# A change to a kernel

A Trainium2 kernel in Tile. Each change is traced through the code before it is run; then its result is given, and at the end why.

## The inputs

From the reference program:

~~~python
D_MODEL = 1024
BATCH = 1
SEQ = 512
DEPTH = 1
CONV_CH = D_MODEL // 2
CONV_WIDTH = 31
MLA_HEADS = 8
QK_NOPE = D_MODEL // 16
QK_ROPE = D_MODEL // 32
V_DIM = D_MODEL // 16
Q_LORA = 3 * D_MODEL // 8
KV_LORA = D_MODEL // 4
N_BRANCH = 2
IN_COLS = 2 * CONV_CH + Q_LORA + KV_LORA + QK_ROPE + N_BRANCH * D_MODEL
MEM_LEN = 256
X_HEADS = 4
X_HEAD_DIM = D_MODEL // 8
D_FF = 4 * D_MODEL
Q_BLOCK = 128
ROPE_THETA = 10000.0
EPS = 1e-6
CHUNK = 128
A_WIDTH = D_MODEL
A_GROUPS = 8
A_GROUP_DIM = A_WIDTH // A_GROUPS
N_HEADS = 16
HEAD_DIM = 64
B_WIDTH = N_HEADS * HEAD_DIM
DILATED_PATTERNS = ((128, 1), (512, 4), (2048, 16))
BLOCK = 128
N_BRANCHES = 2
NEG_INF = -1e30
IN_COLS_2 = 3 * A_WIDTH + 4 * B_WIDTH + N_BRANCHES * D_MODEL
_drawn_inputs = setup_inputs
def setup_inputs(seed=0):
    out = dict(first_inputs(seed))
    for name, value in second_inputs(seed + 1).items():
        if name != "x":
            out[name + "_2"] = value
    return out
def setup_inputs(seed=0):
    import zlib
    import numpy as np
    out = dict(_drawn_inputs(seed))
    spreads = {}
    factors = {'norm_mix_g': 6.6,
     'conv_b': 3.83,
     'conv_ln_g': 6.507,
     'conv_ln_b': 7.825,
     'q_norm_g': 8.0,
     'kv_norm_g': 8.0,
     'norm_xattn_g': 8.0,
     'norm_mem_g': 8.0,
     'norm_mlp_g': 8.065,
     'final_norm_g': 2.682,
     'b_s_2': 8.232,
     'g_v_2': 25.124}
    for name, (base, spread) in spreads.items():
        noise = np.random.default_rng([zlib.crc32(name.encode()), seed]).standard_normal(out[name].shape)
        drawn = base * np.exp(spread * noise) if base else spread * noise
        out[name] = __import__('jax').numpy.asarray(drawn.astype(out[name].dtype))
    for name, factor in factors.items():
        out[name] = (out[name] * factor).astype(out[name].dtype)
    return out
~~~

## The kernel

This version passes the check below. Parts that the changes do not touch are left out, as marked.

~~~python
import math
from contextlib import ExitStack
import numpy as np
import concourse.bass as bass
import concourse.tile as tile
from concourse import mybir
F32 = mybir.dt.float32
F32R = mybir.dt.float32r
I32 = mybir.dt.int32
AF = mybir.ActivationFunctionType
ALU = mybir.AluOpType
PSUM = bass.MemoryType.PSUM
P = 128
T = 512
NB = T // P
D = 1024
KT = D // P
MEM = 256
EPS = 1e-6
CAUSAL = [P, 2 * P, 3 * P, 4 * P]
NEG = -1.0e30
CONV_W = 31
LATE_GATES = 5
CO = [(0, 0, 0), (0, 0, 0), (0, 0, 2), (2, 2, 2)]
NP = 1
GT = [(1, 1, 0), (3, 0, 0), (0, 0, 0), (0, 0, 0)]
IN_ORDER = [(t[0], int(t[1])) for t in "l0 l1 g0 v0 g1 v1 g2 v2 g3 v3 l2 l3 l4".split()]
XN, QN = 8, 8
GELU_C = math.sqrt(2.0 / math.pi)
_COLS = {}
# ... lines 31 to 38 left out
NCOLS = _ncol
C_IDENT, C_SEL, C_INVF, C_PHASE, C_BIAS, NCONST = 0, 128, 256, 257, 258, 258 + T
def f(ap):
    return ap.bitcast(F32)
class Kernel:
    def __init__(self, tc, io):
        self.tc, self.nc, self.io = tc, tc.nc, io
        self.heads = self.p_turn = 0
        self.due = []
    def gcol(self, name, i, n=1):
        c = _COLS[name] + i
        return self.gains[:, c:c + n]
    def weights(self, src, pieces=1, early=150):
        nc = self.nc
        raw = self.wraw.tile([P, 1024], F32, tag="wraw", name="wraw")
        hi = self.wsp.tile([P, 1024], F32R, tag="wh", name="wh")
        lo = self.wsp.tile([P, 1024], F32R, tag="wl", name="wl")
        n = 1024 // pieces
        with self.early(early):
            for c in range(0, 1024, n):
                s = slice(c, c + n)
                nc.sync.dma_start(out=raw[:, s], in_=src[:, s])
                nc.scalar.copy(hi[:, s], raw[:, s])
                nc.vector.tensor_sub(lo[:, s], raw[:, s], f(hi[:, s]))
        return hi, lo
    def defer(self, k, fn):
        self.due.append([k, fn])
    def tick(self):
        for d in self.due:
            d[0] -= 1
        while True:
            d = next((d for d in self.due if d[0] <= 0), None)
            if d is None:
                return
            self.due.remove(d)
            d[1]()
    def flush(self):
        while self.due:
            self.tick()
    def early(self, n):
        return self.tc.high_priority(offset=n)
    def late(self, n):
        return self.tc.high_priority(offset=-n)
    def mm3(self, out, st, mv, start, stop):
        mm = self.nc.tensor.matmul
        mm(out, st[0], mv[0], start=start, stop=False)
        mm(out, st[0], mv[1], start=False, stop=False)
        mm(out, st[1], mv[0], start=False, stop=stop)
    def ntile(self, ps, w, base, kts, x, stride=P, m=P, first=True, last=True):
        for i in range(kts):
            s = slice(base + i * stride, base + i * stride + m)
            self.mm3(ps, (w[0][:, s], w[1][:, s]), x[i], first and i == 0, last and i == kts - 1)
            self.tick()
    def ps_mm(self, name="mm"):
        return self.ps.tile([P, T], F32, tag="mm", name=name, bufs=3)
    def ps_s(self, name="s"):
        return self.ps.tile([P, T], F32, tag="s", name=name, bufs=2)
    def ps_t(self, name="pt"):
        return self.ps.tile([P, T], F32, tag="pt", name=name, bufs=2)
    def ps_o(self, name="o"):
        return self.ps.tile([P, T], F32, tag="o", name=name, bufs=1)
    def t1(self, name="t1", w=T):
        return self.tmp.tile([P, T], F32, tag="t1", name=name, bufs=3)[:, :w]
    def t2(self, name="t2", w=T):
        return self.tmp.tile([P, T], F32, tag="sq", name=name, bufs=2)[:, :w]
    def split(self, hi, lo, src):
        self.nc.scalar.copy(hi, src)
        self.nc.vector.tensor_sub(lo, src, f(hi))
    def split_scaled(self, hi, lo, src, g):
        self.nc.scalar.activation(hi, src, AF.Copy, scale=g)
        self.nc.vector.scalar_tensor_tensor(out=lo, in0=src, scalar=g, in1=f(hi), op0=ALU.mult, op1=ALU.subtract)
    def pairs(self, hi, lo, kts, w=T):
        return [(hi[:, k, :w], lo[:, k, :w]) for k in range(kts)]
    def col_sums(self, accs, w=T, bank=None):
        st = (bank or self.ps_s)("st")
        for b in range(w // P):
            for i, acc in enumerate(accs):
                self.nc.tensor.matmul(st[:, b:b + 1], acc[:, b * P:(b + 1) * P], self.ones[:, 0:1],
                                      start=i == 0, stop=i == len(accs) - 1)
        return st[:, :w // P]
    def rsqrt(self, st, n, name):
        k = st.shape[-1]
        v = self.tiny.tile([P, 4], F32, tag="v", name="v")
        self.nc.vector.tensor_scalar(v[:, :k], st, 1.0 / n, EPS, op0=ALU.mult, op1=ALU.add)
        r = self.tiny.tile([P, 4], F32, tag="r_" + name, name="r_" + name)
        self.nc.gpsimd.tensor_tensor(out=r[:, :k], in0=v[:, :k], in1=self.mhalf[:, :k], op=ALU.pow)
        return r[:, :k]
    def spread(self, r, bank=None):
        k = r.shape[-1]
        bc = (bank or self.ps_s)("bc")
        for b in range(k):
            self.nc.tensor.matmul(bc[:, b * P:(b + 1) * P], r[:, b:b + 1].to_broadcast([P, P]), self.ident, start=True, stop=True)
        return bc[:, :k * P]
    def square(self, src, scale=1.0, w=T):
        sq = self.t2("sq", w)
        self.nc.scalar.activation(sq, src, AF.Square, scale=scale)
        return sq
    def sum_sq(self, srcs, acc, w=T):
        self.nc.scalar.activation(acc, srcs[0], AF.Square)
        for src in srcs[1:-1]:
            self.nc.vector.tensor_add(acc, acc, self.square(src, w=w))
        self.nc.vector.tensor_add(acc, acc, self.square(srcs[-1], w=w))
        return [acc]
    def add_sq(self, acc, src, n, last, scale=1.0):
        if n == 0:
            self.nc.scalar.activation(acc, src, AF.Square, scale=scale)
        else:
            sq = self.square(src, scale)
            (self.nc.vector if n == last else self.nc.gpsimd).tensor_add(acc, acc, sq)
        return [acc]
    def sp_set(self, ap, widths):
        ends = np.cumsum([0] + widths)
        return [ap[:, a:b] for a, b in zip(ends, ends[1:])]
    def head_scores(self, parts, bias, causal, nk=T):
        nc = self.nc
        nm = self.tiny.tile([P, NB], F32, tag="nm", name="nm", bufs=4)
        ls = self.tiny.tile([P, NB], F32, tag="ls", name="ls", bufs=4)
# ... lines 156 to 158 left out
        for i in range(NB):
# ... lines 160 to 162 left out
            for c, (qp, kp) in enumerate(parts):
                nc.tensor.matmul(s[:, :n], qp[:, q], kp[:, :n], start=c == 0, stop=c == len(parts) - 1)
            sp = buf[i]
            b = bias[:, T - n:] if causal else bias[:, :n]
            nc.vector.tensor_tensor_reduce(out=sp, in0=s[:, :n], in1=b, scale=-1.0, scalar=3.0e38,
                                           op0=ALU.add, op1=ALU.min, accum_out=nm[:, i:i + 1])
            nc.scalar.activation(sp, sp, AF.Exp, bias=nm[:, i:i + 1], scale=-1.0, accum_out=ls[:, i:i + 1])
            out.append(sp)
            self.tick()
        rl = self.tiny.tile([P, NB], F32, tag="rl", name="rl", bufs=4)
        nc.vector.reciprocal(rl, ls)
        for i in range(NB):
            if i == 3:
                nc.scalar.activation(out[i], out[i], AF.Copy, scale=rl[:, i:i + 1])
            else:
                nc.vector.tensor_scalar_mul(out[i], out[i], rl[:, i:i + 1])
        return out
    def head_out(self, o, ps, v, causal, first=True, last=True):
        nc = self.nc
        nj = ps[-1].shape[-1] // P
        for j in range(nj):
            i0 = j if causal else 0
            w = T - i0 * P
            pt = self.ps_t()
            for i in range(i0, NB):
                nc.tensor.transpose(pt[:, (i - i0) * P:(i - i0 + 1) * P], ps[i][:, j * P:(j + 1) * P], self.ident)
            ph, pl = self.p_bufs[self.p_turn % len(self.p_bufs)]
            self.p_turn += 1
            vs = v(j)
            if len(vs) == 1 and vs[0].dtype == F32:
                nc.scalar.copy(ph[:, :w], pt[:, :w])
                nc.tensor.matmul(o[:, i0 * P:], vs[0], ph[:, :w], start=first and j == 0, stop=last and j == nj - 1)
                self.tick()
                continue
            self.split(ph[:, :w], pl[:, :w], pt[:, :w])
            for c, (vp, pp) in enumerate([(vp, ph) for vp in vs] + [(vs[0], pl)]):
                nc.tensor.matmul(o[:, i0 * P:], vp, pp[:, :w], start=first and j == 0 and c == 0,
                                 stop=last and j == nj - 1 and c == len(vs))
            self.tick()
    def build(self):
        nc, tc, io = self.nc, self.tc, self.io
        with ExitStack() as es:
            pool = lambda name, bufs=1, **kw: es.enter_context(tc.tile_pool(name=name, bufs=bufs, **kw))
# ... lines 206 to 212 left out
            self.gains = self.cp.tile([P, NCOLS], F32, name="gains")
            nc.sync.dma_start(out=self.gains, in_=io["gains"])
            self.cst = self.cp.tile([P, NCONST], F32, name="cst")
            self.ident = self.cst[:, C_IDENT:C_IDENT + P]
            self.ones = self.cp.tile([P, 1], F32, name="ones")
            nc.vector.memset(self.ones, 1.0)
            self.mhalf = self.cp.tile([P, 4], F32, name="mhalf")
# ... lines 220 to 224 left out
            with ExitStack() as e3:
                b2 = e3.enter_context(tc.tile_pool(name="b2", bufs=1))
                self.h4H = b2.tile([P, KT, T], F32R, name="h4H")
                self.h4L = b2.tile([P, KT, T], F32R, name="h4L")
                self.g12 = self.cp.tile([P, KT], F32, name="g12")
# ... lines 230 to 234 left out
    def block1_front(self, es_outer):
        nc, tc, io = self.nc, self.tc, self.io
        self.h = self.hp.tile([P, KT, T], F32, name="h")
        mg = es_outer.enter_context(tc.tile_pool(name="mg", bufs=1))
        self.mgH = mg.tile([P, KT, T], F32R, name="mgH")
        low = lambda name, dtype=F32R: mg.tile([P, KT, T], dtype, tag="low", name=name)
        self.low = low
        with ExitStack() as es:
            pool = lambda name, bufs=1, **kw: es.enter_context(tc.tile_pool(name=name, bufs=bufs, **kw))
            th = pool("thp").tile([P, 16, T], F32, name="th")
            f1 = pool("f1")
            cqH = f1.tile([P, 5, T], F32R, name="cqH")
            cqL = f1.tile([P, 5, T], F32R, name="cqL")
            keys = [[f1.tile([P, T], F32R, name=f"k{part}{a}") for part in "hl"] for a in range(2)]
            tabs = f1.tile([P, 3, T], F32, name="tabs")
            zc = f1.tile([P, 4, T], F32, tag="z", name="zc")
            self.f1 = f1
            xH, xL, x = self.mgH, low("xL"), self.h
            w_next = self.weights(io["w_in"][0], 2, early=0)
            for k in range(KT):
                nc.sync.dma_start(out=x[:, k, :], in_=io["xT"][:, k, :])
                self.split_scaled(xH[:, k, :], xL[:, k, :], x[:, k, :], self.gcol("norm_mix_g", k))
            xs = self.pairs(xH, xL, KT)
            r = self.rp.tile([P, T], F32, tag="r", name="r")
            rh = self.rp.tile([P, T], F32, tag="rh", name="rh")
            with ExitStack() as ec:
                c1 = ec.enter_context(tc.tile_pool(name="c1", bufs=1))
                zp = f1.tile([P, 4, T + CONV_W - 1], F32, name="zp")
                nc.gpsimd.memset(zp[:, :, 0:CONV_W - 1], 0.0)
                def norm_latent(sqs, width, name):
                    st = self.tiny.tile([P, 4], F32, name="st" + name, bufs=1)
                    nc.vector.tensor_mul(st, self.col_sums(sqs), self.r_tok)
                    nc.vector.tensor_mul(st, st, self.r_tok)
                    rl = self.rsqrt(st, width, name)
                    nc.vector.tensor_mul(rl, rl, self.r_tok)
                    return rl
                taps = []
                def tap(i, j):
                    src = zp[:, i, j:j + T]
                    wj = self.gcol("conv_w", i * CONV_W + j)
                    if j == 0:
                        nc.scalar.activation(zc[:, i, :], src, AF.Identity, scale=wj, bias=self.gcol("conv_b", i))
                    else:
                        nc.vector.scalar_tensor_tensor(out=zc[:, i, :], in0=src, scalar=wj, in1=zc[:, i, :],
                                                       op0=ALU.mult, op1=ALU.add)
                def some_taps(n):
                    for _ in range(min(n, len(taps))):
                        tap(*taps.pop(0))
                def conv_gate(i, ps):
                    g = self.t1("g")
                    nc.vector.tensor_mul(g, ps, rh)
                    tgs[i] = c1.tile([P, T], F32, tag="tg", name="tg", bufs=2)
                    nc.scalar.activation(tgs[i], g, AF.Tanh)
                def conv_value(i, ps):
                    a = self.t1("a")
                    nc.vector.tensor_mul(a, ps, rh)
                    nc.vector.scalar_tensor_tensor(out=zp[:, i, CONV_W - 1:], in0=tgs[i], scalar=1.0, in1=a,
                                                   op0=ALU.add, op1=ALU.mult)
                    taps.extend((i, j) for j in range(CONV_W))
                tgs = {}
                cr = c1.tile([P, 2, T], F32, name="cr")
                def x_norm(sqs):
                    with self.early(500):
                        self.r_tok = self.rsqrt(self.col_sums(sqs), D, "f")
                        bc = self.spread(self.r_tok)
                        nc.scalar.mul(rh, bc, 0.5)
                        nc.scalar.copy(r, bc)
                def q_norm(sqs):
                    rl = norm_latent(sqs, 384, "q")
                    def go():
                        bc = self.spread(rl)
                        for a in range(2):
                            nc.vector.tensor_mul(tabs[:, a, :], tabs[:, a, :], bc)
                    self.defer(5, go)
                def kv_norm(sqs):
                    rl = norm_latent(sqs, 256, "kv")
                    def go():
                        bc = self.spread(rl)
                        for i in range(2):
                            c = cr[:, i, :]
                            nc.vector.tensor_mul(c, c, bc)
                            self.split_scaled(cqH[:, 3 + i, :], cqL[:, 3 + i, :], c, self.gcol("kv_norm_g", i))
                    self.defer(5, go)
                def k_rope(ps):
# ... lines 319 to 321 left out
                    tH = c1.tile([P, T], F32R, name="krtH")
                    tL = c1.tile([P, T], F32R, name="krtL")
                    self.split(tH, tL, t)
                    sel = c1.tile([P, P], F32R, name="selr")
                    nc.scalar.copy(sel, self.cst[:, C_SEL:C_SEL + P])
                    def go():
                        kp = self.ps_t("kp")
                        nc.tensor.matmul(kp, sel, tH, start=True, stop=False)
                        nc.tensor.matmul(kp, sel, tL, start=False, stop=True)
                        for (kh, kl), rows in zip(keys, (slice(64, P), slice(0, 64))):
                            self.split(kh[rows, :], kl[rows, :], kp[rows, :])
                    self.defer(6, go)
                def step(n):
                    nonlocal w_next, acc, sqs
                    if n < 30 - LATE_GATES:
                        w = w_next
                        if n < 29 - LATE_GATES:
                            w_next = self.weights(io["w_in"][n + 1], early=0 if n < 2 else 150)
                    else:
                        w = self.weights(io["w_in"][n])
                    ps = self.ps_mm()
                    if n == 1:
                        nc.sync.dma_start(out=self.cst, in_=io["consts"])
                        sqs = self.sum_sq([x[:, k, :] for k in range(KT)][::-1], self.rp.tile([P, T], F32, tag="acc", name="acc"))
                        self.defer(XN, lambda sqs=sqs: x_norm(sqs))
                        self.rope_tables(tabs)
                    self.ntile(ps, w, 0, KT, xs)
                    kind, c = IN_ORDER[n] if n < 13 else ("", 0)
                    if kind == "g":
                        conv_gate(c, ps)
                    elif kind == "v":
                        conv_value(c, ps)
                    elif kind == "l":
                        name, i, last = ("q_norm_g", c, 2) if c < 3 else ("kv_norm_g", c - 3, 1)
                        if c < 3:
                            nc.scalar.activation(cqH[:, c, :], ps, AF.Copy, scale=self.gcol(name, i))
                        else:
                            nc.scalar.copy(cr[:, i, :], ps)
                        if i == 0:
                            acc = c1.tile([P, T], F32, tag="accl", name="accl", bufs=2)
                        sqs = self.add_sq(acc, ps, i, last)
                        if c < 3:
                            nc.vector.scalar_tensor_tensor(out=cqL[:, c, :], in0=ps, scalar=self.gcol(name, i), in1=f(cqH[:, c, :]),
                                                           op0=ALU.mult, op1=ALU.subtract)
                        if i == last:
                            self.defer(QN if c == 2 else 6, lambda fn=(q_norm if c == 2 else kv_norm), sqs=sqs: fn(sqs))
                    elif n == 13:
                        k_rope(ps)
                    else:
                        y = self.t1("y")
                        nc.vector.tensor_mul(y, ps, rh)
                        nc.scalar.activation(th[:, n - 14, :], y, AF.Tanh)
                    some_taps(5)
                acc = sqs = None
                for n in range(30 - LATE_GATES):
                    step(n)
            self.att = pool("att")
            self.mla(th, cqH, cqL, keys, tabs, zc, [lambda n=n: step(n) for n in range(30 - LATE_GATES, 30)], lambda: some_taps(len(taps)))
    def rope_tables(self, tabs):
        nc, io = self.nc, self.io
        pi = self.tmp.tile([P, T], I32, tag="t1", name="posi", bufs=3)
# ... lines 383 to 396 left out
        ph = self.tiny.tile([P, 1], F32, name="ph")
# ... lines 398 to 401 left out
        warm = self.tiny.tile([P, 1], F32, name="warm")
# ... lines 403 to 408 left out
    def conv_norm(self, zc, yH, yL):
        nc = self.nc
        lnh = self.tiny.tile([P, 8], F32, name="lnh", bufs=1)
# ... lines 412 to 418 left out
        def mean():
            m = self.tiny.tile([P, 4], F32, tag="mean", name="mean")
            nc.vector.tensor_scalar_mul(m, self.col_sums([a], bank=self.ps_mm), 1.0 / 512)
            self.defer(4, lambda: center(m))
        def center(m):
            bc = self.spread(m, self.ps_mm)
            acc = self.rp.tile([P, T], F32, tag="acc", name="acc")
            for i, z in enumerate(zs):
                nc.vector.tensor_sub(z, z, bc)
                sqs = self.add_sq(acc, z, i, 3)
            self.defer(9, lambda: var(sqs))
        def var(sqs):
            rs = self.rsqrt(self.col_sums(sqs, bank=self.ps_mm), 512, "ln")
            self.defer(4, lambda: norm(rs))
        def norm(rs):
            bc = self.spread(rs, self.ps_mm)
            for i, z in enumerate(zs):
                nc.vector.tensor_mul(z, z, bc)
                t = self.t2("lt")
                nc.scalar.activation(t, z, AF.Tanh, scale=lnh[:, i:i + 1], bias=lnh[:, 4 + i:5 + i])
                nc.scalar.activation(z, z, AF.Identity, scale=lnh[:, i:i + 1], bias=lnh[:, 4 + i:5 + i])
                nc.vector.scalar_tensor_tensor(out=z, in0=t, scalar=1.0, in1=z, op0=ALU.add, op1=ALU.mult)
        def parts():
            for i, z in enumerate(zs):
                self.split(yH[:, i, :], yL[:, i, :], z)
        self.defer(4, mean)
        return parts
    def v_pads(self):
        pads = []
        for i in range(2):
            t = self.att.tile([P, NB, 3, 64], F32, name=f"vp{i}")
            self.nc.gpsimd.memset(t[:, :, 1, :], 0.0)
            pads.append(t)
        return pads
    def fill_pad(self, pad, v, p):
        src = v[:, :, p * P:(p + 1) * P].rearrange("q b (a x) -> q b a x", a=2)
        self.nc.scalar.copy(pad[:, :, 0:3:2, :], src)
    def pad_of(self, pad, a):
        def get(j):
            return [pad[:, j].rearrange("q a x -> q (a x)")[:, a * 64:a * 64 + P]]
        return get
    def v_parts(self):
        return [self.att.tile([P, NB, 2, 2, 64], F32R, name=f"vp{i}") for i in range(2)]
    def fill_v(self, vp, v, p):
        src = v[:, :, p * P:(p + 1) * P].rearrange("q b (a x) -> q b a x", a=2)
        self.split(vp[:, :, :, 0, :], vp[:, :, :, 1, :], src)
    def v_of(self, vp, a):
        def get(j):
            return [vp[:, j, a, :, :].rearrange("q h x -> q (h x)")]
        return get
    def fold(self, o, a):
        rows, other = (slice(0, 64), slice(64, P))[::1 - 2 * a]
        t = self.att.tile([P, T], F32, tag="fold", name="fold", bufs=2)[rows, :]
        self.nc.scalar.copy(t, o[other, :])
        self.nc.vector.tensor_add(t, o[rows, :], t)
        return t
    def mla(self, th, cqH, cqL, keys, tabs, zc, gates, last_taps):
        nc, tc, io = self.nc, self.tc, self.io
        att = self.att
        lat_q = self.pairs(cqH, cqL, 3)
        lat_kv = [(cqH[:, 3 + k, :], cqL[:, 3 + k, :]) for k in range(2)]
        oH = att.tile([P, 4, T], F32R, name="oH")
        oL = att.tile([P, 4, T], F32R, name="oL")
        vraw = self.h[:, 0:4, :]
        yH, yL = self.mgH[:, 0:4, :], self.mgH[:, 4:8, :]
        spare = self.h[:, 4:8, :].rearrange("p k t -> p (k t)")
        def buffers(tiles):
            self.sp_bufs = [self.sp_set(spare[:, :1280], CAUSAL), self.sp_set(spare[:, 1280:], CAUSAL[:3]) + [tiles[0]]]
            self.p_bufs = [(t, None) for t in tiles[1:]]
        buffers([th[:, i, :] for i in (13, 14, 15)])
        w = self.weights(io["w_uv"])
        for b in range(NB):
            ps = self.ps_mm()
            for k in range(2):
                s = slice(b * P, (b + 1) * P)
                m = slice(k * T, (k + 1) * T)
                self.mm3(ps, (lat_kv[k][0][:, s], lat_kv[k][1][:, s]), (w[0][:, m], w[1][:, m]), k == 0, k == 1)
                self.tick()
# ... lines 497 to 499 left out
        def project(p):
            w = self.weights(io["w_uqk"][p])
            kp = self.ps_mm()
            self.ntile(kp, w, 768, 2, lat_kv)
            for (kh, kl), rows in zip(keys, (slice(0, 64), slice(64, P))):
                self.split(kh[rows, :], kl[rows, :], kp[rows, :])
            self.fill_pad(pads[p % 2], vraw, p)
            qs = []
            for a in range(2):
                qp = self.ps_mm()
                self.ntile(qp, w, a * 384, 3, lat_q)
                q = self.t1("q")
                nc.vector.tensor_mul(q, qp, tabs[:, a, :])
                qh = att.tile([P, T], F32R, tag="qh", name="qh", bufs=2)
                ql = att.tile([P, T], F32R, tag="ql", name="ql", bufs=2)
# ... lines 515 to 517 left out
        def scores(p, a, qs):
            (qh, ql), (kh, kl) = qs[a], keys[a]
            return self.head_scores([(qh, kh), (qh, kl), (ql, kh)], bias, True)
        def conv_out(n, w):
            ps = self.ps_mm()
            self.ntile(ps, w, (n % 2) * 512, 4, self.pairs(yH, yL, 4))
            nc.vector.scalar_tensor_tensor(out=th[:, n, :], in0=th[:, n, :], scalar=1.0, in1=ps, op0=ALU.add, op1=ALU.mult)
        def conv_outs(n):
            nonlocal out_w, n_out
            for _ in range(n):
                if n_out % 2 == 0:
                    out_w = self.weights(io["w_conv_out"][n_out // 2])
                conv_out(n_out, out_w)
                n_out += 1
        out_w, n_out = None, 0
        qs = project(0)
        def more(p, i):
            for _ in range(GT[p][i]):
                gates.pop(0)()
            conv_outs(CO[p][i])
        for p in range(4):
# ... lines 539 to 545 left out
            if p == 0:
                last_taps()
            self.head_out(o, pr0, self.pad_of(pads[p % 2], 0), True, last=False)
            more(p, 1)
            if p < 3:
                qs = project(p + 1)
            if p == NP:
                conv_parts = self.conv_norm(zc, yH, yL)
            if p == NP + 1:
                self.flush()
                conv_parts()
            more(p, 2)
            self.head_out(o, pr1, self.pad_of(pads[p % 2], 1), True, first=False)
            self.split(oH[:, p, :], oL[:, p, :], o)
        for k in range(0, KT, 4):
            nc.sync.dma_start(out=self.h[:, k:k + 4, :], in_=io["xT"][:, k:k + 4, :])
        os = self.pairs(oH, oL, 4)
        self.mgL = self.low("mgL")
        def merge(n, ps):
            m = self.t1("m")
            nc.vector.scalar_tensor_tensor(out=m, in0=th[:, 8 + n, :], scalar=1.0, in1=ps, op0=ALU.add, op1=ALU.mult)
            nc.vector.tensor_add(m, m, th[:, n, :])
            self.split(self.mgH[:, n, :], self.mgL[:, n, :], m)
        ws = [self.weights(io["w_mla_out"][n2]) for n2 in range(2)]
        pss = [self.ps_mm() for n in range(3)]
        for n in range(3):
            self.ntile(pss[n], ws[n // 2], (n % 2) * 512, 3, os[:3], last=False)
        for n in range(3):
            self.ntile(pss[n], ws[n // 2], (n % 2) * 512 + 3 * P, 1, os[3:], first=False)
            merge(n, pss[n])
        for n in range(3, KT):
            w = ws[1] if n == 3 else w
            if n > 3 and n % 2 == 0:
                w = self.weights(io["w_mla_out"][n // 2])
            ps = self.ps_mm()
            self.ntile(ps, w, (n % 2) * 512, 4, os)
            merge(n, ps)
    def xattn_part(self, es_outer):
        nc, tc, io = self.nc, self.tc, self.io
        h = self.h
        with ExitStack() as es:
            x2 = es.enter_context(tc.tile_pool(name="hg2", bufs=1))
            hgH = x2.tile([P, KT, T], F32R, name="hgH")
            hgL = x2.tile([P, KT, T], F32R, name="hgL")
            x2 = es.enter_context(tc.tile_pool(name="att2", bufs=1))
            qH, qL = self.mgH[:, 4:8, :], self.mgL[:, 4:8, :]
            self.p_bufs = [[x2.tile([P, T], F32R, name=f"p{part}{i}") for part in "hl"] for i in range(4)]
            self.sp_bufs = [self.sp_set(x2.tile([P, NB * MEM], F32, name=f"sp{i}"), [MEM] * NB) for i in range(3)]
            x2 = es.enter_context(tc.tile_pool(name="x2", bufs=1))
            me = x2.tile([P, KT, MEM], F32, name="me")
            meH = x2.tile([P, KT, MEM], F32R, name="meH")
            meL = x2.tile([P, KT, MEM], F32R, name="meL")
            rm = x2.tile([P, MEM], F32, name="rm")
            kxH = x2.tile([P, 4, MEM], F32R, name="kxH")
            kxL = x2.tile([P, 4, MEM], F32R, name="kxL")
            vxH = x2.tile([P, 2, T], F32R, name="vxH")
            vxL = x2.tile([P, 2, T], F32R, name="vxL")
            zero = self.cst[:, C_BIAS:C_BIAS + MEM]
            nc.sync.dma_start(out=me, in_=io["memT"])
            acc = self.rp.tile([P, T], F32, tag="rh", name="accm")
            for k in range(KT):
                self.split_scaled(meH[:, k, :], meL[:, k, :], me[:, k, :], self.gcol("norm_mem_g", k))
            sqs = self.sum_sq([me[:, k, :] for k in range(KT)], acc[:, :MEM], MEM)
            def mem_norm(sqs=sqs):
                self.rm_tok = self.rsqrt(self.col_sums(sqs, MEM), D, "m")
                self.defer(8, lambda: nc.scalar.copy(rm, self.spread(self.rm_tok)))
            self.defer(12, mem_norm)
            mes = self.pairs(meH, meL, KT, MEM)
            def keys(n):
                w = self.weights(io["w_xk"][n])
                ps = self.ps_mm()[:, :MEM]
                self.ntile(ps, w, 0, KT, mes)
                t = self.t1("kx", MEM)
                nc.vector.tensor_mul(t, ps, rm)
                self.split(kxH[:, n, :], kxL[:, n, :], t)
            def values():
                pss = [self.ps_mm() for _ in range(2)]
                for c in range(4):
                    w = self.weights(io["w_xv"][c])
                    for b in range(2):
                        for kk in range(2):
                            k = 2 * c + kk
                            s, m = slice(b * P, (b + 1) * P), slice(kk * T, (kk + 1) * T)
                            self.mm3(pss[b], (meH[:, k, s], meL[:, k, s]), (w[0][:, m], w[1][:, m]), k == 0, k == KT - 1)
                for b in range(2):
                    self.split_scaled(vxH[:, b, :], vxL[:, b, :], pss[b], self.rm_tok[:, b:b + 1])
            acc = self.rp.tile([P, T], F32, tag="acc", name="acc")
            mgs = self.pairs(self.mgH, self.mgL, KT)
            for n in range(KT):
                w = self.weights(io["w_out"][n])
                ps = self.ps_mm()
                self.ntile(ps, w, 0, KT, mgs)
                hn = h[:, n, :]
                nc.vector.scalar_tensor_tensor(out=hn, in0=ps, scalar=0.5, in1=hn, op0=ALU.mult, op1=ALU.add)
                self.split_scaled(hgH[:, n, :], hgL[:, n, :], hn, self.gcol("norm_xattn_g", n))
                sqs = self.add_sq(acc, hn, n, KT - 1)
                if n in (2, 4, 6, 7):
                    keys((2, 4, 6, 7).index(n))
            r = self.rp.tile([P, T], F32, tag="r", name="r")
            nc.scalar.mul(r, self.spread(self.rsqrt(self.col_sums(sqs), D, "x")), 128.0 ** -0.5)
            hgs = self.pairs(hgH, hgL, KT)
            for n in range(4):
                w = self.weights(io["w_xq"][n])
                ps = self.ps_mm()
                self.ntile(ps, w, 0, KT, hgs)
                t = self.t1("qx")
                nc.vector.tensor_mul(t, ps, r)
                self.split(qH[:, n, :], qL[:, n, :], t)
            oxH = self.mgH[:, 0:4, :]
            oxL = self.mgL[:, 0:4, :]
            prs = [None] * 4
            for n in range(4):
                qh, ql, kh, kl = (x[:, n, :] for x in (qH, qL, kxH, kxL))
                prs[n] = self.head_scores([(qh, kh), (qh, kl), (ql, kh)], zero, False, MEM)
                if n == 0:
                    values()
                if n >= 1:
                    self.x_out(n - 1, prs[n - 1], vxH, vxL, oxH, oxL)
            self.x_out(3, prs[3], vxH, vxL, oxH, oxL)
            oxs = self.pairs(oxH, oxL, 4)
            acc = self.rp.tile([P, T], F32, tag="acc", name="acc")
            for n2 in range(4):
                w = self.weights(io["w_xo"][n2])
                for n in (2 * n2, 2 * n2 + 1):
                    ps = self.ps_mm()
                    self.ntile(ps, w, (n % 2) * 512, 4, oxs)
                    nc.vector.tensor_add(h[:, n, :], h[:, n, :], ps)
                    self.sqs = self.add_sq(acc, h[:, n, :], n, KT - 1)
    def x_out(self, n, pr, vxH, vxL, oxH, oxL):
        o = self.ps_o()
        s = slice(n * P, (n + 1) * P)
        self.head_out(o, pr, lambda j: (vxH[:, j, s], vxL[:, j, s]), False)
        self.split(oxH[:, n, :], oxL[:, n, :], o)
    def mlp_part(self, es):
        nc, tc, io = self.nc, self.tc, self.io
        h = self.h
        x3 = es.enter_context(tc.tile_pool(name="x3", bufs=1))
        hgH = x3.tile([P, KT, T], F32R, name="h3H")
        hgL = x3.tile([P, KT, T], F32R, name="h3L")
        hidH = x3.tile([P, 16, T], F32R, name="hidH")
        hidL = x3.tile([P, 16, T], F32R, name="hidL")
        for k in range(KT):
            self.split_scaled(hgH[:, k, :], hgL[:, k, :], h[:, k, :], self.gcol("norm_mlp_g", k))
        r2 = self.rp.tile([P, T], F32, tag="r", name="r")
        nc.scalar.activation(r2, self.spread(self.rsqrt(self.col_sums(self.sqs), D, "x")), AF.Square)
        hgs = self.pairs(hgH, hgL, KT)
        hids = self.pairs(hidH, hidL, 16)
        acc1 = self.rp.tile([P, T], F32, tag="acc", name="acc")
        acc2 = self.rp.tile([P, T], F32, tag="rh", name="acc2")
        for c in range(2):
            for n in range(16):
                w = self.weights(io["w_mlp1"][16 * c + n])
                ps = self.ps_mm()
                self.ntile(ps, w, 0, KT, hgs)
                t = self.t1("t")
                nc.scalar.activation(t, ps, AF.Relu)
# ... lines 702 to 704 left out
            for n in range(KT):
                ps = self.ps_mm()
                for half in range(2):
                    w = self.weights(io["w_mlp2"][c, n, half])
                    self.ntile(ps, w, 0, 8, hids[8 * half:], first=half == 0, last=half == 1)
                hn = h[:, n, :]
                t = self.t1("t")
                nc.vector.tensor_mul(t, ps, r2)
                nc.vector.tensor_add(hn, hn, t)
                if c == 1:
                    self.split_scaled(self.h4H[:, n, :], self.h4L[:, n, :], hn, self.g12[:, n:n + 1])
                    self.sqs1 = self.add_sq(acc1, hn, n, KT - 1)
                    self.sqs2 = self.add_sq(acc2, hn, n, KT - 1, self.gcol("final_norm_g", n))
    def block2(self, es):
        nc, tc, io = self.nc, self.tc, self.io
        h = self.h
        pool = lambda name, bufs=1, e=es: e.enter_context(tc.tile_pool(name=name, bufs=bufs))
        hgH, hgL = self.h4H, self.h4L
        yb = pool("yb")
        ybH = yb.tile([P, KT, T], F32R, name="ybH")
        ybL = yb.tile([P, KT, T], F32R, name="ybL")
        r1 = self.rsqrt(self.col_sums(self.sqs1), D, "h")
        st2 = self.tiny.tile([P, 4], F32, name="st2")
# ... lines 728 to 730 left out
        rt = self.tiny.tile([P, 4], F32, name="rt", bufs=1)
        nc.vector.tensor_mul(rt, r1, r2)
        rth = self.tiny.tile([P, 4], F32, name="rth", bufs=1)
        nc.vector.tensor_scalar_mul(rth, rt, 0.5)
        bc = self.spread(rt)
        r = self.rp.tile([P, T], F32, tag="r", name="r")
        rh = self.rp.tile([P, T], F32, tag="rh", name="rh")
        nc.scalar.copy(r, bc)
        nc.scalar.mul(rh, bc, 0.5)
        hgs = self.pairs(hgH, hgL, KT)
        def token_major(wname, half, banks):
            pss = banks()
            for c in range(4):
                w = self.weights(io[wname][half, c])
                for b in range(NB):
                    for kk in range(2):
                        k = 2 * c + kk
                        s, m = slice(b * P, (b + 1) * P), slice(kk * T, (kk + 1) * T)
                        self.mm3(pss[b], (hgH[:, k, s], hgL[:, k, s]), (w[0][:, m], w[1][:, m]), k == 0, k == KT - 1)
            return pss
        banks0 = lambda: [self.ps_mm(), self.ps_mm(), self.ps_t(), self.ps_t()]
        banks1 = lambda: [self.ps_mm(), self.ps_s(), self.ps_s(), self.ps_o()]
        with ExitStack() as ea:
            self.att = att = ea.enter_context(tc.tile_pool(name="att3", bufs=1))
            v = att.tile([P, NB, D], F32, name="v")
            self.p_bufs = [[att.tile([P, T], F32R, name=f"p{part}{i}") for part in "hl"] for i in range(3)]
            self.sp_bufs = [self.sp_set(att.tile([P, 1280], F32, name=f"sp{i}"), CAUSAL) for i in range(2)]
            rq = att.tile([P, T], F32, name="rq")
            nc.scalar.mul(rq, r, 0.125)
            for half, banks in ((0, banks0), (1, banks1)):
                pss = token_major("w_v", half, banks)
                for b in range(NB):
                    nc.scalar.activation(v[:, b, half * T:(half + 1) * T], pss[b], AF.Copy, scale=rt[:, b:b + 1])
            pads = self.v_parts()
            x1 = es.enter_context(tc.tile_pool(name="x1", bufs=1, space=bass.MemoryType.DRAM)).tile([NB, P, D], F32, name="x1")
            for k in range(KT):
                nc.vector.tensor_scalar_mul(h[:, k, :], h[:, k, :], self.gcol("final_norm_g", k))
            def residual(half, b):
                ps = self.ps_t()
                for q in range(4):
                    nc.tensor.transpose(ps[:, q * P:(q + 1) * P], h[:, 4 * half + q, b * P:(b + 1) * P], self.ident)
                t = self.t1("x1t")
                nc.scalar.activation(t, ps, AF.Copy, scale=r1[:, b:b + 1])
                nc.sync.dma_start(out=x1[b, :, half * T:(half + 1) * T], in_=t)
            halves = (slice(0, 64), slice(64, P))
            def project(wname, rr, p):
                w = self.weights(io[wname][p])
                ps = self.ps_mm()
                self.ntile(ps, w, 0, KT, hgs)
                t = self.t1("t" + wname)
                nc.vector.tensor_mul(t, ps, rr)
                return t
            def queries(p):
                t = project("w_q", rq, p)
                ql = att.tile([P, T], F32R, tag="ql", name="ql", bufs=2)
                parts = []
                for a, (rows, other) in enumerate((halves, halves[::-1])):
                    qq = att.tile([P, T], F32R, tag=f"qq{a}", name="qq", bufs=2)
                    nc.scalar.copy(qq[rows, :], t[rows, :])
                    nc.vector.tensor_sub(ql[rows, :], t[rows, :], f(qq[rows, :]))
                    nc.scalar.copy(qq[other, :], t[rows, :])
                    parts.append((qq, ql[rows, :]))
                return parts
            def keys(p):
                t = project("w_k", r, p)
                parts = []
                for a, (rows, other) in enumerate((halves, halves[::-1])):
                    kk = att.tile([P, T], F32R, tag=f"kk{a}", name="kk", bufs=2)
                    nc.scalar.copy(kk[rows, :], t[rows, :])
                    nc.vector.tensor_sub(kk[other, :], t[rows, :], f(kk[rows, :]))
                    parts.append((kk, kk[rows, :]))
                self.fill_v(pads[p % 2], v, p)
                return parts
            def scores(p, a, qk):
                bias = att.tile([P, T], F32, tag="bias", name="bias", bufs=2)
                nc.sync.dma_start(out=bias, in_=io["bias2"][2 * p + a])
                return self.head_scores(list(zip(qk[0][a], qk[1][a])), bias, True)
            def gate(p):
                w = self.weights(io["w_bgate"][p])
                ps = self.ps_mm()
                self.ntile(ps, w, 0, KT, hgs)
                yh = att.tile([P, T], F32, tag="yh", name="yh", bufs=2)
                nc.vector.tensor_mul(yh, ps, rh)
                t = self.t1("tb")
                nc.scalar.activation(t, yh, AF.Tanh)
                nc.vector.scalar_tensor_tensor(out=yh, in0=t, scalar=1.0, in1=yh, op0=ALU.add, op1=ALU.mult)
                return yh
            def out(p, a, pr, yh):
                o = self.ps_o()
                self.head_out(o, pr, self.v_of(pads[p % 2], a), True)
                y = yh[halves[a], :]
                nc.vector.tensor_mul(y, y, self.fold(o, a))
            qk, pr = [queries(0), keys(0)], [None, None]
            yh = gate(0)
            for p in range(8):
# ... lines 826 to 830 left out
                if p == 7:
                    av0 = token_major("w_av", 0, lambda: [self.ps_mm(), self.ps_mm(), self.ps_mm(), self.ps_s()])
                if p < 7:
                    k_next = keys(p + 1)
                out(p, 1, pr[1], yh)
                if p < 7:
                    yh_next = gate(p + 1)
                residual(*divmod(p, 4))
                self.split(ybH[:, p, :], ybL[:, p, :], yh)
                if p < 7:
                    qk, yh = [q_next, k_next], yh_next
        self.block2_back(es, x1, hgs, (ybH, ybL), rth, rh, token_major, banks0, banks1, av0)
    def block2_back(self, es, x1, hgs, yb, rth, rh, token_major, banks0, banks1, av0):
        nc, tc, io = self.nc, self.tc, self.io
        h = self.h
        ybH, ybL = yb
        ga = es.enter_context(tc.tile_pool(name="ga", bufs=1))
        vnH = ga.tile([P, NB, D], F32R, name="vnH")
        vnL = ga.tile([P, NB, D], F32R, name="vnL")
        mb = ga.tile([P, KT, T], F32, name="mb")
        gel = h.rearrange("p (b c) t -> p b (c t)", b=NB)
        ssv = ga.tile([P, NB, 2], F32, name="ssv")
        wsH = ga.tile([P, 8, P], F32R, name="wsH")
        wsL = ga.tile([P, 8, P], F32R, name="wsL")
        bs = ga.tile([P, 8, P], F32, name="bs")
# ... lines 856 to 861 left out
        def gelu(out, yh):
            u = self.t1("u")
            nc.scalar.activation(u, yh, AF.Square)
            nc.vector.tensor_scalar(u, u, 4 * 0.044715, 1.0, op0=ALU.mult, op1=ALU.add)
            nc.vector.tensor_mul(u, u, yh)
            nc.scalar.activation(u, u, AF.Tanh, scale=2 * GELU_C)
            nc.vector.scalar_tensor_tensor(out=out, in0=u, scalar=1.0, in1=yh, op0=ALU.add, op1=ALU.mult)
        def gated(n, gname, wname, srcs, out):
            w = self.weights(io[gname][n])
            ps = self.ps_mm()
            self.ntile(ps, w, 0, KT, hgs)
            t = ga.tile([P, T], F32, tag="t2", name="t2", bufs=2)
            nc.vector.tensor_mul(t, ps, rh)
            nc.scalar.activation(t, t, AF.Tanh)
            w = self.weights(io[wname][n])
            ps = self.ps_mm()
            self.ntile(ps, w, 0, KT, srcs)
            nc.vector.scalar_tensor_tensor(out=out, in0=t, scalar=1.0, in1=ps, op0=ALU.add, op1=ALU.mult)
        for half in range(2):
            pss = token_major("w_av", 1, lambda: [self.ps_s(), self.ps_t(), self.ps_t(), self.ps_o()]) if half else av0
            for b in range(NB):
                yh = self.t1("yv")
                nc.scalar.activation(yh, pss[b], AF.Copy, scale=rth[:, b:b + 1])
                gv = gel[:, b, half * T:(half + 1) * T]
                gelu(gv, yh)
                sq = self.t1("sq")
                nc.scalar.activation(sq, gv, AF.Square, accum_out=ssv[:, b, half:half + 1])
        sv = self.tiny.tile([P, NB], F32, name="sv")
        nc.vector.tensor_add(sv, ssv[:, :, 0], ssv[:, :, 1])
        rv = self.rsqrt(sv, D, "v")
        for b in range(NB):
            self.split_scaled(vnH[:, b, :], vnL[:, b, :], gel[:, b, :], rv[:, b:b + 1])
        ybs = self.pairs(ybH, ybL, KT)
# ... lines 895 to 897 left out
        for g in range(8):
            parts = []
            for wname in ("w_au", "w_agate"):
                w = self.weights(io[wname][g])
                ps = self.ps_mm()
                self.ntile(ps, w, 0, KT, hgs)
                yh = ga.tile([P, T], F32, tag="yh" + wname, name="yh", bufs=2)
                nc.vector.tensor_mul(yh, ps, rh)
                if wname == "w_au":
                    gelu(yh, yh)
                else:
                    t = self.t1("ta")
                    nc.scalar.activation(t, yh, AF.Tanh)
# ... lines 911 to 914 left out
            mx = self.ps_t("mx")
            for c in range(NB):
                s = slice(g * P, (g + 1) * P)
                self.mm3(mx[:, c * P:(c + 1) * P], (vnH[:, c, s], vnL[:, c, s]), (wsH[:, g, :], wsL[:, g, :]), True, True)
            ya = self.t1("ya")
            nc.vector.scalar_tensor_tensor(out=ya.rearrange("p (c t) -> p c t", c=NB), in0=mx.rearrange("p (c t) -> p c t", c=NB),
                                           scalar=self.gcol("g_v_2", g), in1=bs[:, g:g + 1, :].to_broadcast([P, NB, P]),
                                           op0=ALU.mult, op1=ALU.add)
            nc.vector.tensor_mul(ya, ya, gate)
# ... lines 924 to 932 left out
        y = gel
        for b in range(NB):
            nc.sync.dma_start(out=y[:, b, :], in_=x1[b])
        gf = ga.tile([P, D], F32, name="gf")
        nc.sync.dma_start(out=gf, in_=io["g_final_row"].to_broadcast([P, D]))
        ss = ga.tile([P, NB, 2], F32, name="ss")
        def half_block(half, b, ps):
            yb_ = y[:, b, half * T:(half + 1) * T]
            nc.vector.scalar_tensor_tensor(out=yb_, in0=ps, scalar=0.5, in1=yb_, op0=ALU.mult, op1=ALU.add)
            nc.scalar.activation(self.t2("sq"), yb_, AF.Square, accum_out=ss[:, b, half:half + 1])
            if half == 0:
                nc.vector.tensor_mul(yb_, yb_, gf[:, :T])
        def products(ps, b, cs, ws):
            for c in cs:
                for kk in range(2):
                    k = 2 * c + kk
                    s, m = slice(b * P, (b + 1) * P), slice(kk * T, (kk + 1) * T)
                    self.mm3(ps, (mH[:, k, s], mL[:, k, s]), (ws[c][0][:, m], ws[c][1][:, m]), k == 0, k == KT - 1)
        for half, banks in ((0, banks0), (1, banks1)):
            pss = banks()
            for cs in ((0,), (1,), (2, 3)):
                ws = {c: self.weights(io["w_out2"][half, c]) for c in cs}
                for b in range(NB):
                    products(pss[b], b, cs, ws)
                    if cs[-1] == 3:
                        half_block(half, b, pss[b])
                        if half == 1:
                            sv = self.tiny.tile([P, 1], F32, tag="sv1", name="sv1")
# ... lines 961 to 967 left out
def _tiles(w, nb=P):
    k, n = w.shape
    return np.ascontiguousarray(w.reshape(k // P, P, n // nb, nb).transpose(2, 1, 0, 3)).reshape(n // nb, P, -1)
def _pairs_of(t):
    n, p, c = t.shape
    return np.ascontiguousarray(t.reshape(n // 2, 2, p, c).transpose(0, 2, 1, 3)).reshape(n // 2, p, 2 * c)
def _moving(w):
    k = w.shape[0]
    return np.ascontiguousarray(w.reshape(k // 256, 2, P, T).transpose(0, 2, 1, 3)).reshape(k // 256, P, 2 * T)
def _feat(v):
    return np.asarray(v).reshape(-1, P).T
# ... lines 979 to 1049 left out
def kernel(**inputs):
    import concourse.bacc as bacc
    from concourse.bass_utils import run_bass_kernel_spmd
    arrays = _layout(inputs)
    nc = bacc.Bacc("TRN2", target_bir_lowering=False, num_devices=1)
    io = {k: nc.dram_tensor(k + "_dram", v.shape, mybir.dt.from_np(v.dtype), kind="ExternalInput").ap() for k, v in arrays.items()}
    io["out"] = nc.dram_tensor("out_dram", (NB, P, D), F32, kind="ExternalOutput").ap()
    with tile.TileContext(nc, schedule_with_timeline_sim=True) as tc:
        Kernel(tc, io).build()
    r = run_bass_kernel_spmd(nc, [{k + "_dram": v for k, v in arrays.items()}], core_ids=[0])
    got = r.results[0]["out_dram"]
    return np.asarray(got).reshape(1, T, D)
~~~

## The check

Each version is built for the chip and then run in the instruction-level simulator with its race detector on. The run must end, and the outputs must be finite and agree with the reference within bounds. A version can fail by a data race, a semaphore race, a deadlock, NaN or inf, wrong values, a read of memory that it has not written, or a refusal by the build. The simulator fills memory that was never written with NaN and refuses most reads of bytes that still belong to an earlier tile. Tile gives a tile its slot at its first write; tiles of one tag take their slots in the order in which the code first writes them, while other ready work may be reordered; a deadlock over slots is found when the kernel is built. The race detector takes semaphore waits and drains, with what follows from them, as order. Queue order serves between TensorE's matmuls and transposes, except in the row-tile case below; on another engine it does not order a compute instruction's write after an earlier compute instruction's read, whatever the distance. It also counts as data races, when nothing orders them, two engines on one PSUM bank and 32-partition quadrant, reads included; two matmuls from different row tiles of one tiling mode into one bank and quadrant; and two Pool instructions in which different Q7 cores both read or both write the same 16 partitions, the cores being counted from each operand's start partition. A wait on an engine's compute instruction covers its earlier compute instructions. Most reads of SBUF or PSUM bytes last written under another tensor's name are refused, padding included.

## Change 1, to the kernel above

~~~diff
--- before.py
+++ after.py
@@ -584,13 +584,6 @@
         nc, tc, io = self.nc, self.tc, self.io
         h = self.h
         with ExitStack() as es:
-            x2 = es.enter_context(tc.tile_pool(name="hg2", bufs=1))
-            hgH = x2.tile([P, KT, T], F32R, name="hgH")
-            hgL = x2.tile([P, KT, T], F32R, name="hgL")
-            x2 = es.enter_context(tc.tile_pool(name="att2", bufs=1))
-            qH, qL = self.mgH[:, 4:8, :], self.mgL[:, 4:8, :]
-            self.p_bufs = [[x2.tile([P, T], F32R, name=f"p{part}{i}") for part in "hl"] for i in range(4)]
-            self.sp_bufs = [self.sp_set(x2.tile([P, NB * MEM], F32, name=f"sp{i}"), [MEM] * NB) for i in range(3)]
             x2 = es.enter_context(tc.tile_pool(name="x2", bufs=1))
             me = x2.tile([P, KT, MEM], F32, name="me")
             meH = x2.tile([P, KT, MEM], F32R, name="meH")
@@ -600,6 +593,13 @@
             kxL = x2.tile([P, 4, MEM], F32R, name="kxL")
             vxH = x2.tile([P, 2, T], F32R, name="vxH")
             vxL = x2.tile([P, 2, T], F32R, name="vxL")
+            x2 = es.enter_context(tc.tile_pool(name="hg2", bufs=1))
+            hgH = x2.tile([P, KT, T], F32R, name="hgH")
+            hgL = x2.tile([P, KT, T], F32R, name="hgL")
+            x2 = es.enter_context(tc.tile_pool(name="att2", bufs=1))
+            qH, qL = self.mgH[:, 4:8, :], self.mgL[:, 4:8, :]
+            self.p_bufs = [[x2.tile([P, T], F32R, name=f"p{part}{i}") for part in "hl"] for i in range(4)]
+            self.sp_bufs = [self.sp_set(x2.tile([P, NB * MEM], F32, name=f"sp{i}"), [MEM] * NB) for i in range(3)]
             zero = self.cst[:, C_BIAS:C_BIAS + MEM]
             nc.sync.dma_start(out=me, in_=io["memT"])
             acc = self.rp.tile([P, T], F32, tag="rh", name="accm")
@@ -639,8 +639,8 @@
                 nc.vector.scalar_tensor_tensor(out=hn, in0=ps, scalar=0.5, in1=hn, op0=ALU.mult, op1=ALU.add)
                 self.split_scaled(hgH[:, n, :], hgL[:, n, :], hn, self.gcol("norm_xattn_g", n))
                 sqs = self.add_sq(acc, hn, n, KT - 1)
-                if n in (2, 4, 6, 7):
-                    keys((2, 4, 6, 7).index(n))
+                if n in (5, 6, 7, 7):
+                    keys((5, 6, 7, 7).index(n))
             r = self.rp.tile([P, T], F32, tag="r", name="r")
             nc.scalar.mul(r, self.spread(self.rsqrt(self.col_sums(sqs), D, "x")), 128.0 ** -0.5)
             hgs = self.pairs(hgH, hgL, KT)
~~~

### Trace

1. The diff, hunk by hunk.
 - Hunk 1 removes the pools `hg2` (hgH, hgL) and `att2` (p_bufs, sp_bufs) from the top of `xattn_part`.
 - Hunk 2 puts them back after pool `x2` (me, meH, meL, rm, kxH, kxL, vxH, vxL). Shapes, names and dtypes are unchanged. The SBUF address order of the three pools changes.
 - Hunk 3 changes the tuple that decides after which `w_out` column block `keys` runs, and the index it receives. It touches kxH/kxL slices, tag "mm", tag "t1" and the weight tags.

2. Pool order: is any name used before it exists? `qH, qL = self.mgH[:, 4:8, :], self.mgL[:, 4:8, :]` is a pair of views. The first use of p_bufs and sp_bufs is in `head_scores` and `head_out`, further on. `x2` is rebound, but each tile has its own variable. All three pools are entered in `es` and leave with it. The names close.

3. Space: the three pools are held together before and after, and their tiles are the same, so the sum does not move.

4. Addresses: which older bytes lie under pool `x2` now? It is the first pool opened in this stack. The pools of `block1_front` that ended, beginning with `thp`, were opened right after `mg`. With stack placement, x2 begins where `th` began.
 - me takes 8*256*4 = 8192 bytes, as do meH and meL, reaching 24576; rm takes 1024, reaching 25600.
 - kxH takes 4096 (25600 to 29696) and kxL 4096 (29696 to 33792).
 - `th` spans 16*512*4 = 32768 bytes, so the x2 tiles overlay th and the beginning of f1.

5. Does the load of `me` race with the last reads of `th`, such as `nc.vector.tensor_add(m, m, th[:, n, :])` in `merge`? Tile makes every semaphore, and the release of an earlier tile depends on all its accessors, so the DMA into `me` waits for them. Those merges need w_mla_out weights, none of which depends on `me`. Neither a race nor a cycle appears here.

6. The loop of hunk 3, by hand. For n = 0 to 4 the test `n in (5, 6, 7, 7)` is false, so keys does not run. At n = 5, `.index(5)` is 0, so keys(0). At n = 6, index 1, keys(1). At n = 7, `.index(7)` returns the first match, 2, so keys(2). The loop ends at KT = 8. The duplicate 7 gives no second call, since the `if` runs once per n. keys(3) never runs.
 In the old tuple (2, 4, 6, 7), n = 7 has index 3, and all four calls occurred.

7. Is `rm` ready for the later keys? mem_norm is deferred 12 ticks and its copy 8 more; each w_out block ticks 8 times. The copy is emitted during n = 2, and keys(0) now comes after n = 5. `nc.vector.tensor_mul(t, ps, rm)` therefore has its writer first. This closes.

8. PSUM and temporaries: keys takes one "mm" bank of three and one "t1" of three, each consumed within the call. By n = 7, ps of `w_out` has been read by its `scalar_tensor_tensor`. No slot is held across the calls, so nothing sticks.

9. Who writes kxH[:, 3, :] and kxL[:, 3, :]? The only writer is `self.split(kxH[:, n, :], kxL[:, n, :], t)` inside keys. With n = 0, 1, 2, bytes 28672 to 29696 of the pool (kxH slice 3) and 32768 to 33792 (kxL slice 3) get no write. No memset of these tiles is printed, and `xattn_part` is printed whole.

10. Who reads them? The loop `for n in range(4)` takes `qh, ql, kh, kl = (x[:, n, :] for x in (qH, qL, kxH, kxL))`. At n = 3 `head_scores` issues `nc.tensor.matmul(s[:, :n], qp[:, q], kp[:, :n], ...)` with kp = kxH[:, 3, :], then kxL[:, 3, :]. The matmuls of n = 0, 1, 2 are fine.
 kxH as a tile has its slot from keys(0), so the build has a slot and dependencies for the other slices; a reader of slice 3 just has no producer to wait on.
 What lies there? By step 4, kxH slice 3 covers part of th[:, 14, :], which was written by the tanh gates and used as a probability buffer. kxL slice 3 starts just past th, in the former f1 area. These bytes belong to earlier tiles, and the check refuses such a read. Were the placement different and the bytes virgin, they would be NaN and still never written.

11. Remaining place: `values()` runs at n == 0 and writes both b slices of vxH and vxL, so `x_out` reads written bytes.

12. Several lines of `head_scores` and `build` are left out, but the printed matmul reads kp over its full MEM columns.
 Ranking: the pool move is harmless by itself. The missing keys(3) is certain on every schedule, and its first effect is the n = 3 score matmul reading key bytes nobody wrote under kxH. The forecast is a refused read of stale or unwritten memory, ahead of any NaN or wrong value in the output.

Verdict before the run: it reads memory that it has not written, or goes out of bounds (chance of passing: 2 in 100).

### Result

The version read memory that it had not written, or went out of bounds.

~~~text
RuntimeError: Attempt to read data for sbuf tensor kxH_2501 (id: 293) accessed memory that's potentially conflicting with
  - th_94 (line 244, 
~~~

## Trying a fix

Steps 6, 9 and 10 found this fault. Tensor `kxH_2501` (id 293) is the `kxH` with the unwritten slice 3; `th_94`, line 244, is the `th` beneath it; the message is cut there. A repair must supply `keys(3)`, still after n = 7.

~~~diff
--- before.py
+++ after.py
@@ -640,6 +640,7 @@
                 self.split_scaled(hgH[:, n, :], hgL[:, n, :], hn, self.gcol("norm_xattn_g", n))
                 sqs = self.add_sq(acc, hn, n, KT - 1)
-                if n in (5, 6, 7, 7):
-                    keys((5, 6, 7, 7).index(n))
+                for i, at in enumerate((5, 6, 7, 7)):
+                    if at == n:
+                        keys(i)
             r = self.rp.tile([P, T], F32, tag="r", name="r")
             nc.scalar.mul(r, self.spread(self.rsqrt(self.col_sums(sqs), D, "x")), 128.0 ** -0.5)
~~~

Positions 0 to 3 now each match one n, so `keys` writes all four slices, the last two after n = 7, with the pool order kept. Two calls in a row rotate the "mm", "t1" and weight slots, but each uses its tiles within the call, and `rm` is written long before. No tile is added. The remaining risk is a second fault from the moved pools, hidden by this read; their bytes wait on released tiles, so it weighs little. Chance of passing: 94 in 100.

The patched version passed the check.

The patched version passed the check, as forecast; it was not run on a chip. The run confirms that a fourth key call cures the fault, and that the moved pools bring no second one in this form. The patch keeps the pool order and the late calls. It gives up only the single `if` in favour of a loop. Neither the pool move nor the delay was run alone.

## Why change 1 failed

The deciding rule comes from the check's description: most reads of SBUF or PSUM bytes last written under another tensor's name are refused, as this one was. Before the change, the four distinct entries of `(2, 4, 6, 7)` gave each key slice its writer. A chip would be harmed: by the code, no instruction computes the fourth head's keys, so its scores would come from whatever the bytes hold (not run).

The trace in hindsight. The forecast was right. Steps 6, 9 and 10 decided it, and they hold. Recounted: slice 3 starts at 25600 + 3 * 1024 = 28672; kxL slice 3 starts at 32768, the end of th; the rm copy is emitted at tick 20, inside the n = 2 block of ticks 17 to 24. Step 4 assumed stack placement, which the conflict with th supports. Step 10 left stale against virgin bytes open; the message settles stale for kxH. The part of it that is shown names neither the slice nor the reading instruction; by the printed code slice 3 is the only slice of kxH left unwritten, and only the score matmuls of n = 3 read it. The patched version passed with the pools moved, which fits steps 2 to 5.

To carry over. When a schedule tuple that also serves as an index through `.index(n)` is changed, list the indices it really yields: a repeated entry drops one call, and then every reader of that call's slice has to be checked for a writer.
